# A change to a kernel

A Trainium2 kernel in Tile for eight cores. Each change is traced through the code before it is run; then its result is given, and at the end why.

## The inputs

From the reference program:

~~~python
D_MODEL = 2048
BATCH = 1
SEQ = 256
DEPTH = 1
GRID_W = 64
MEM_LEN = 256
ATT_HEAD_DIM = 128
ATT_WIDTH = D_MODEL // 2
ATT_HEADS = ATT_WIDTH // ATT_HEAD_DIM
ATT_KV_HEADS = 2
Q_BLOCK = 128
ROPE_THETA = 10000.0
ML_WIDTH = D_MODEL - ATT_WIDTH
ML_HEADS = 4
ML_V_DIM = ML_WIDTH // ML_HEADS
ML_QK_DIM = ML_V_DIM // 2
ML_CHUNK = 64
MIX_WIDTH = ATT_WIDTH + ML_WIDTH
IN_SPLITS = (ATT_WIDTH, ATT_KV_HEADS * ATT_HEAD_DIM, ATT_KV_HEADS * ATT_HEAD_DIM,
             ML_HEADS * ML_QK_DIM, ML_HEADS * ML_QK_DIM, ML_WIDTH, ML_WIDTH,
             2 * ML_HEADS, 2 * ML_HEADS)
IN_TOTAL = sum(IN_SPLITS)
XA_HEADS = 4
XA_HEAD_DIM = D_MODEL // XA_HEADS
PEER_HEADS = 8
PEER_NKEYS = 128
PEER_EXPERTS = PEER_NKEYS * PEER_NKEYS
PEER_TOPK = 16
PEER_QDIM = 256
PEER_BLOCK = 128
ALPHA = (2.0 * DEPTH) ** 0.25
BETA = (8.0 * DEPTH) ** -0.25
LN_EPS = 1e-5
RMS_EPS = 1e-6
kernel_name = "hybrid_attn_mlstm_peer_encoder"
_first_inputs = setup_float32
~~~

The reference program's inputs, by name, type and shape, before any split over the cores:

~~~text
x: bfloat16 [1, 256, 2048]
mem: bfloat16 [1, 256, 2048]
w_in: bfloat16 [1, 2048, 4624]
b_igate: bfloat16 [1, 2, 4]
b_fgate: bfloat16 [1, 2, 4]
att_q_norm: bfloat16 [1, 128]
att_k_norm: bfloat16 [1, 128]
ml_norm: bfloat16 [1, 1024]
w_out: bfloat16 [1, 2048, 2048]
ln1_g: bfloat16 [1, 2048]
ln1_b: bfloat16 [1, 2048]
xa_wq: bfloat16 [1, 2048, 2048]
xa_wk: bfloat16 [1, 2048, 2048]
xa_wv: bfloat16 [1, 2048, 2048]
xa_wo: bfloat16 [1, 2048, 2048]
ln2_g: bfloat16 [1, 2048]
ln2_b: bfloat16 [1, 2048]
peer_wq: bfloat16 [1, 2048, 2048]
peer_subkeys: bfloat16 [1, 8, 2, 128, 128]
peer_u: bfloat16 [1, 16384, 2048]
peer_v: bfloat16 [1, 16384, 2048]
ln3_g: bfloat16 [1, 2048]
ln3_b: bfloat16 [1, 2048]
~~~

## The kernel

This version passes the check below. Parts that the changes do not touch are left out, as marked.

~~~python
import numpy as np
import concourse.bass as bass
from concourse import mybir
ACT = mybir.ActivationFunctionType
ALU = mybir.AluOpType
AX = mybir.AxisListType
BF = mybir.dt.bfloat16
F32 = mybir.dt.float32
U32 = mybir.dt.uint32
ALPHA = float(2.0 ** 0.25)
RG = [list(range(8))]
_dump = None
# ... lines 13 to 56 left out
def kernel(tc, ins, outs):
    nc = tc.nc
    V, S, G, T, D = nc.vector, nc.scalar, nc.gpsimd, nc.tensor, nc.sync
    out = outs[0]
    def dump(name, ap):
        if _dump is not None:
            _dump(nc, name, ap)
# ... lines 64 to 71 stand in the diff
            t = psm.tile([128, 512], F32, tag="mm", name="mm")
            return t
        def trp():
            return pst.tile([128, 4, 128], BF, tag="tr", name="tr")
        cur = [32768]
        def et(name, shape, dt=F32):
            n = 1
            for d_ in shape[1:]:
                n *= d_
            n = (n * (2 if dt == BF else 4) + 31) // 32 * 32
            t = big.tile(shape, dt, name=name, offset=cur[0])
            cur[0] += n
            assert cur[0] <= 65536
            return t
        class Ring:
            def __init__(self, name, shape, dt, n):
                self.ts = [et("%s%d" % (name, i), shape, dt) for i in range(n)]
# ... lines 89 to 92 left out
        E0 = 65536
        W0 = E0 + 49152
        S0, S1, S2, S3, S4, S5, S7 = 131584, 139776, 147968, 156160, 164352, 172544, 180800
# ... lines 96 to 100 left out
        cse = et("cse", [128, cnp.shape[1] - nlate])
        def C(k, lo=0, hi=None):
            o, w = co[k]
            hi = w if hi is None else hi
# ... lines 105 to 118 stand in the diff
        gb = sm.tile([128, 16], BF, name="gb")
        A_.dma_start(out=gb[:, 0:8], in_=ins["b_igate"][0].rearrange("a b -> (a b)").unsqueeze(0).to_broadcast([128, 8]))
        A_.dma_start(out=gb[:, 8:16], in_=ins["b_fgate"][0].rearrange("a b -> (a b)").unsqueeze(0).to_broadcast([128, 8]))
        A_.dma_start(out=cse[:], in_=cdram[:, nlate:])
        qkn = sm.tile([128, 2, 128], BF, name="qkn")
        A_.dma_start(out=qkn[:, 0, :], in_=ins["att_q_norm"][0:1, :].to_broadcast([128, 128]))
        A_.dma_start(out=qkn[:, 1, :], in_=ins["att_k_norm"][0:1, :].to_broadcast([128, 128]))
        prow = sm.tile([72, 128], BF, name="prow")
        for n, k in enumerate(["ln1_g", "ln1_b", "ln2_g", "ln2_b"]):
            A_.dma_start(out=prow[16 * n:16 * n + 16, :], in_=ins[k][0, :].rearrange("(c p) -> c p", p=128))
        A_.dma_start(out=prow[64:72, :], in_=ins["ml_norm"][0, :].rearrange("(c p) -> c p", p=128))
        wslice(w_att[:, :, 0:128], pid * 128, 128)
        wslice(w_att[:, :, 128:256], 1024 + (pid // 4) * 128, 128)
# ... lines 132 to 168 stand in the diff
        V.tensor_copy(out=iotab[:], in_=C("iota"))
        selb = sm.tile([128, 64], BF, name="selb")
        V.tensor_copy(out=selb[:], in_=C("sel"))
        onesf = sm.tile([128, 128], F32, name="onesf")
        V.memset(onesf[:], 1.0)
        onesb = sm.tile([128, 128], BF, name="onesb")
        V.memset(onesb[:], 1.0)
        eps5 = sm.tile([128, 1], F32, name="eps5")
# ... lines 177 to 193 stand in the diff
        dgR = Ring("dg", [128, 2, 2, 128], F32, 1)
        daR = Ring("da", [128, 256], F32, 2)
        WtR = Ring("Wt", [128, 256], BF, 4)
        hmR = Ring("hm", [128, 256], F32, 2)
        jkR = Ring("jk", [128, 256], BF, 2)
        mlbR = Ring("mlb", [128, 128], BF, 2)
# ... lines 200 to 205 stand in the diff
        gi = et("gi", [128, 2, 2])
        pgt = mm()
        for j in range(2):
            for k in range(16):
                T.matmul(pgt[:, 16 * j:16 * j + 16], lhsT=xT[:, k, j * 128:(j + 1) * 128], rhs=w_g[:, k, :], start=(k == 0), stop=(k == 15))
        V.tensor_tensor(out=gall[:], in0=pgt[:, 0:32].rearrange("p (j g) -> p j g", j=2), in1=gb[:].unsqueeze(1).to_broadcast([128, 2, 16]), op=ALU.add)
        V.tensor_copy(out=gi[:], in_=gall[:, :, bass.ds(hd, 2, step=4)])
        V.tensor_copy(out=lsg[:], in_=gall[:, :, bass.ds(hd + 8, 2, step=4)])
        V.scalar_tensor_tensor(out=lse[:], in0=lsg[:], scalar=-1.0, in1=lsg[:], op0=ALU.mult, op1=ALU.max)
# ... lines 215 to 220 stand in the diff
        for (j, d, terms) in seqs:
            o = pf[:, 2 * j + d:2 * j + d + 1]
            for n, (w, jj) in enumerate(terms):
                T.matmul(o, lhsT=(C(w) if w else onesf[:]), rhs=lf(jj, d), start=(n == 0), stop=(n == len(terms) - 1))
        Fc = tile_tmp("Fc", [128, 2, 2])
        V.tensor_copy(out=Fc[:], in_=pf[:, 0:4].rearrange("p (a b) -> p a b", a=2))
        gg = tile_tmp("gg", [128, 2, 2])
        V.tensor_tensor(out=gg[:], in0=gi[:], in1=Fc[:], op=ALU.subtract)
        dg = dgR()
# ... lines 230 to 235 stand in the diff
        cm = tile_tmp("cm", [128, 2, 2])
        junk = tile_tmp("junk", [128, 256])
        for j in range(2):
            for d in range(2):
                if d == 0:
                    lo, hi, mk = (0, 128, C("mf", 128, 256)) if j == 0 else (0, 256, C("mf"))
                else:
                    lo, hi, mk = (0, 256, C("mb")) if j == 0 else (128, 256, C("mb", 0, 128))
                V.tensor_tensor_reduce(out=junk[:, 0:hi - lo], in0=grow[:, d * 256 + lo:d * 256 + hi], in1=mk,
                                       scale=1.0, scalar=0.0, op0=ALU.add, op1=ALU.max, accum_out=cm[:, j, d:d + 1])
        flo = tile_tmp("flo", [128, 2, 2])
        V.tensor_tensor(out=flo[:], in0=Fc[:], in1=cm[:], op=ALU.add)
        S.activation(out=flo[:], in_=flo[:], func=ACT.Exp, scale=-1.0)
        dg2 = dgR()
# ... lines 250 to 271 stand in the diff
            for a in range(2):
                V.scalar_tensor_tensor(out=qk[:, j, a, :], in0=pa[j][:, a * 128:(a + 1) * 128], scalar=ssq[:, 2 * j + a:2 * j + a + 1],
                                       in1=qkn[:, a, :], op0=ALU.mult, op1=ALU.mult)
        rot = et("rot", [128, 2, 2, 128], F32)
        qkb = et("qkb", [128, 2, 2, 128], BF)
        aT = [et("aqT", [128, 2, 128], BF), et("akT", [128, 2, 128], BF)]
        for j in range(2):
            cosj = C("cos", j * 128, (j + 1) * 128)
            sinj = C("sin", j * 128, (j + 1) * 128)
            qv = qk[:, j].rearrange("p a (h r f) -> p a h r f", h=2, r=2)
            rv = rot[:, j].rearrange("p a (h r f) -> p a h r f", h=2, r=2)
            sv = sinj.rearrange("p (h r f) -> p h r f", h=2, r=2)
            for r in range(2):
                V.tensor_tensor(out=rv[:, :, :, r, :], in0=qv[:, :, :, 1 - r, :],
# ... lines 286 to 301 stand in the diff
            V.reduce_max(out=nmax[:, j:j + 1], in_=ps[:, 0:256], axis=AX.X)
            V.tensor_scalar(out=nmax[:, j:j + 1], in0=nmax[:, j:j + 1], scalar1=-sc_att, scalar2=None, op0=ALU.mult)
            pr = prR()
            S.activation(out=pr[:], in_=ps[:, 0:256], func=ACT.Exp, scale=sc_att, bias=nmax[:, j:j + 1], accum_out=rsum[:, j:j + 1])
# ... lines 306 to 344 stand in the diff
        Wt = {}
        for d, sc, lo, hi, mk in [(0, 0, 0, 256, C("mb")), (0, 1, 128, 256, C("mb", 0, 128)),
                                  (1, 0, 0, 128, C("mf", 128, 256)), (1, 1, 0, 256, C("mf"))]:
            da = daR()
            V.tensor_tensor(out=da[:, lo:hi], in0=mk, in1=crow[:, d * 256 + lo:d * 256 + hi], op=ALU.subtract)
            S.activation(out=da[:, lo:hi], in_=da[:, lo:hi], func=ACT.Exp, bias=gg[:, sc, d:d + 1])
# ... lines 351 to 356 stand in the diff
            for d in range(2):
                p = mm()
                scs = [0, 1] if (d == 0) == (j == 1) else [j]
                for n, sc in enumerate(scs):
                    T.matmul(p[:, 0:257], lhsT=Wt[(d, sc)][:, j * 128:(j + 1) * 128], rhs=vaug[:, sc, 0:257],
# ... lines 362 to 366 left out
        msq = tile_tmp("msq", [128, 2])
        mlp = trp()
        for j in range(2):
            hm = hmR()
            V.tensor_scalar(out=hm[:], in0=pn[(j, 0)][:, 0:256], scalar1=rden[:, j, 0:1], scalar2=None, op0=ALU.mult)
            V.scalar_tensor_tensor(out=hm[:], in0=pn[(j, 1)][:, 0:256], scalar=rden[:, j, 1:2], in1=hm[:], op0=ALU.mult, op1=ALU.add)
            jk = jkR()
            S.activation(out=jk[:], in_=hm[:], func=ACT.Square, accum_out=msq[:, j:j + 1])
# ... lines 375 to 381 stand in the diff
        with tc.collective(replica_groups=RG, shared_outs=[cat[:]], sems=2) as cc:
            for a in range(2):
# ... lines 384 to 389 stand in the diff
            sq = sm.tile([128, 2, 256], BF, name="sq" + name, tag="r1", bufs=2)
            V.tensor_tensor(out=sq[:], in0=zs[:], in1=zs[:], op=ALU.mult)
            pz = mm()
            for a, src in enumerate((zs, sq)):
                for m in range(2):
                    T.matmul(pz[0:1, a * 256:(a + 1) * 256], lhsT=onesb[:, 0:1], rhs=src[:, m, :], start=(m == 0), stop=(m == 1))
            stp = sm.tile([1, 512], F32, name="stp" + name, tag="stp")
            V.tensor_copy(out=stp[:], in_=pz[0:1, :])
            with tc.collective(replica_groups=RG, shared_outs=[zT[:], st8[:]], sems=2) as cc:
                n0 = cc.remote_dma_broadcast_einops(zT[:], zs[:].rearrange("p a b -> p (a b)"), remote_sem=cc.sems[0], repeat="R p f -> S p R f")
                n1 = cc.remote_dma_broadcast_einops(st8[:], stp[:], remote_sem=cc.sems[1], repeat="R p f -> S (R p) f")
                cc.wait_inc(cc.sems[0], n0, acquire=[zT[:]])
                cc.wait_inc(cc.sems[1], n1, acquire=[st8[:]])
            return zT[:].rearrange("p r (m t) -> p (r m) t", m=2), st8
        def col_stats(st8, name):
            pc = mm()
# ... lines 406 to 412 left out
            V.tensor_tensor(out=cs[:, :, 3:4], in0=cs[:, :, 3:4], in1=cs[:, :, 0:1], op=ALU.add)
            S.activation(out=cs[:, :, 1:2], in_=cs[:, :, 3:4], func=ACT.Ln, scale=-1.0, bias=eps5[:])
            S.activation(out=cs[:, :, 1:2], in_=cs[:, :, 1:2], func=ACT.Exp, scale=-0.5)
            return cs
        def row_stats(st8, name, dt):
            pr_ = mm()
            T.matmul(pr_[:], lhsT=onesf[0:8, :], rhs=st8[:], start=True, stop=True)
            rs = bt("rs1", [128, 2, 256], S1 + 4096, F32) if name == "1" else sm.tile([128, 2, 256], dt, name="rs" + name)
# ... lines 421 to 424 left out
            V.scalar_tensor_tensor(out=vr[:], in0=pr_[:, 256:512], scalar=1.0 / 2048, in1=vr[:], op0=ALU.mult, op1=ALU.subtract)
            S.activation(out=vr[:], in_=vr[:], func=ACT.Ln, bias=eps5[:])
            S.activation(out=rs[:, 1, :], in_=vr[:], func=ACT.Exp, scale=-0.5)
# ... lines 428 to 466 stand in the diff
            T.matmul(p[:, 0:256], lhsT=onesb[:], rhs=PZ[:, k, 0:256], start=(k == 0), stop=(k == 15))
# ... lines 468 to 509 stand in the diff
        cs1 = col_stats(st81, "1")
        st = sm.tile([128, 4], F32, name="st1")
        V.tensor_copy(out=st[:], in_=cs1[:, bass.ds(half, 1), :].rearrange("p a b -> p (a b)"))
        sx = sm.tile([128, 256], F32, name="sx", tag="mfr")
        V.scalar_tensor_tensor(out=sx[:], in0=c12[:, 0, :], scalar=st[:, 2:3], in1=px[:, 0:256], op0=ALU.mult, op1=ALU.add)
        V.scalar_tensor_tensor(out=sx[:], in0=sx[:], scalar=st[:, 1:2], in1=c12[:, 1, :], op0=ALU.mult, op1=ALU.add)
        xm = sm.tile([128, 2], F32, name="xm")
        V.reduce_max(out=xm[:, 0:1], in_=sx[:], axis=AX.X)
        V.tensor_scalar(out=xm[:, 0:1], in0=xm[:, 0:1], scalar1=-1.0, scalar2=None, op0=ALU.mult)
        S.activation(out=sx[:], in_=sx[:], func=ACT.Exp, bias=xm[:, 0:1], accum_out=xm[:, 1:2])
# ... lines 520 to 525 stand in the diff
        pxs = sm.tile([128, 256], BF, name="pxs")
        V.tensor_copy(out=pxs[:], in_=tp[:, 0:2, :].rearrange("p a b -> p (a b)"))
        pxT = bt("pxT", [128, 8, 256], E0 + 28672)
        with tc.collective(replica_groups=RG, shared_outs=[pxT[:]], sems=1) as cc:
            (r,) = cc.sems
            n = cc.remote_dma_broadcast_einops(pxT[:], pxs[:], remote_sem=r, repeat="R p f -> S p R f")
            cc.wait_inc(r, n, acquire=[pxT[:]])
        rs1 = row_stats(st81, "1", F32)
        ax1 = bt("ax1", [128, 2, 256], S1 + 2048, F32)
        V.tensor_tensor(out=ax1[:], in0=z1s[:], in1=rs1[:, 0, :].unsqueeze(1).to_broadcast([128, 2, 256]), op=ALU.subtract)
        V.tensor_tensor(out=ax1[:], in0=ax1[:], in1=rs1[:, 1, :].unsqueeze(1).to_broadcast([128, 2, 256]), op=ALU.mult)
        for m in range(2):
            V.tensor_scalar(out=ax1[:, m, :], in0=ax1[:, m, :], scalar1=g1o[:, m:m + 1], scalar2=g1o[:, 2 + m:3 + m], op0=ALU.mult, op1=ALU.add)
        z2s = bt("z2s", [128, 2, 256], 0)
        p = mm()
        for m in range(2):
            for h in range(4):
                for mc in range(2):
                    T.matmul(p[:, m * 256:(m + 1) * 256], lhsT=Vp[:, 2 * h + mc, m * 128:(m + 1) * 128],
                             rhs=pxT[:, 2 * h:2 * h + 2, mc * 128:(mc + 1) * 128], start=(h == 0 and mc == 0), stop=(h == 3 and mc == 1))
            V.tensor_tensor(out=z2s[:, m, :], in0=ax1[:, m, :], in1=p[:, m * 256:(m + 1) * 256], op=ALU.add)
        dump("z2s", z2s[:])
        z2v, st82 = send_z(z2s, S2, "2")
# ... lines 549 to 556 stand in the diff
            for k in range(16):
                T.matmul(p[:, 0:256], lhsT=z2v[:, k, j * 128:(j + 1) * 128], rhs=Wp[:, k, :], start=(k == 0), stop=(k == 15))
            pss.append(p)
        rs2 = row_stats(st82, "2", BF)
        cs2 = col_stats(st82, "2")
        x2T = bt("x2T", [128, 16, 256], S3)
        for k4 in range(4):
            xv = x2T[:, 4 * k4:4 * k4 + 4, :]
            V.tensor_tensor(out=xv, in0=z2v[:, 4 * k4:4 * k4 + 4, :], in1=rs2[:, 0, :].unsqueeze(1).to_broadcast([128, 4, 256]), op=ALU.subtract)
            V.tensor_tensor(out=xv, in0=xv, in1=rs2[:, 1, :].unsqueeze(1).to_broadcast([128, 4, 256]), op=ALU.mult)
            for k in range(4 * k4, 4 * k4 + 4):
                S.activation(out=x2T[:, k, :], in_=x2T[:, k, :], func=ACT.Identity, scale=lnT[:, 32 + k:33 + k], bias=lnT[:, 48 + k:49 + k])
        x2o = sm.tile([128, 16, 32], BF, name="x2o")
        V.tensor_scalar(out=x2o[:], in0=x2T[:, :, bass.ds(pid * 32, 32)], scalar1=ALPHA, scalar2=None, op0=ALU.mult)
        iotaE = bt("iotaE", [128, 128, 32], E0 + 16384)
        G.tensor_copy(out=iotaE[:], in_=iotab[:].unsqueeze(2).to_broadcast([128, 128, 32]))
        pack = sm.tile([128, 2, 48], BF, name="pack")
        for j in range(2):
            gcur = [E0 + j * 8192 // 2]
            def gt(name, shape, dt=F32):
                n = 4
                for d_ in shape[1:]:
# ... lines 579 to 609 left out
            S.activation(out=gx[:, 0:16], in_=bs[:], func=ACT.Exp, bias=gx[:, 16:17], accum_out=gx[:, 17:18])
# ... lines 611 to 620 left out
            for c in range(2):
                eq = bt("eq%d%d" % (j, c), [128, 16, 16], E0 + 8192 + 2048 + 1024 * (2 * j + c), F32)
                X = V
                X.tensor_tensor(out=eq[:], in0=abf[:, c, :].unsqueeze(2).to_broadcast([128, 16, 16]),
                                in1=C("iota", 0, 16).unsqueeze(1).to_broadcast([128, 16, 16]), op=ALU.is_equal)
                X.tensor_tensor(out=eq[:], in0=eq[:], in1=tif[:, c, :].unsqueeze(1).to_broadcast([128, 16, 16]), op=ALU.mult)
# ... lines 627 to 632 stand in the diff
        pks = sm.tile([48, 256], BF, name="pks")
        V.tensor_copy(out=pks[:], in_=tp[0:48, 0:2, :].rearrange("p a b -> p (a b)"))
        ijg = sm.tile([128, 3, 32], BF, name="ijg")
        with tc.collective(replica_groups=RG, shared_outs=[ijg[:]], sems=1) as cc:
            (r,) = cc.sems
            n = 0
# ... lines 639 to 644 stand in the diff
        bc = lambda y, lo, hi: ijg[:, y, :].unsqueeze(1).to_broadcast([128, hi - lo, 32])
        V.tensor_tensor(out=OI[:], in0=iotaE[:], in1=bc(0, 0, 128), op=ALU.is_equal)
        V.tensor_tensor(out=OI[:], in0=OI[:], in1=bc(2, 0, 128), op=ALU.mult)
        V.tensor_tensor(out=OJ[:], in0=iotaE[:], in1=bc(1, 0, 128), op=ALU.is_equal)
        for t4 in range(8):
            pg = mm()
# ... lines 651 to 654 left out
            S.activation(out=gv, in_=pg[:].rearrange("p (t i) -> p t i", t=4), func=ACT.Copy)
        Gr = bt("Gr", [128, 8, 512], E0 + 8192)
        with tc.collective(replica_groups=RG, shared_outs=[Gr[:]], sems=1) as cc:
            (r,) = cc.sems
# ... lines 659 to 675 stand in the diff
            A_.dma_start(out=l3[32 * q:32 * q + 32, 1, :], in_=ins["ln3_b"][0:1, q * 512:(q + 1) * 512].to_broadcast([32, 512]))
        for i in range(16):
            V.tensor_tensor(out=aTt[:, i].rearrange("p b s q -> p s b q"), in0=Hg[:, i, :].rearrange("p (s b q) -> p s b q", s=8, b=2),
                            in1=Gr[:, :, i * 32:(i + 1) * 32].rearrange("p s (b q) -> p s b q", b=2), op=ALU.mult)
        dump("aTt", aTt[:].rearrange("p i b s q -> p i (b s q)"))
        pfin = mm()
        rcv = []
        for db in range(4):
            part = bt("part%d" % db, [128, 2, 512], S3 + 2048 * db, BF)
            for b in range(2):
                p = mm()
                for i in range(16):
                    T.matmul(p[:], lhsT=aTt[:, i, b].rearrange("p s q -> p (s q)"), rhs=vsl[(db, i)], start=(i == 0), stop=(i == 15))
                if b == 0:
                    S.activation(out=part[:, b, :], in_=p[:], func=ACT.Copy)
                else:
                    V.tensor_copy(out=part[:, b, :], in_=p[:])
            rc = bt("rc%d" % db, [128, 2, 512], S2 + 2048 * db)
            with tc.collective(replica_groups=RG, shared_outs=[rc[:]], sems=1) as cc:
                (r,) = cc.sems
                n = cc.remote_dma_broadcast_einops(rc[:], part[:], remote_sem=r, rearrange="R (S q) b c -> S (R q) b c")
                cc.wait_inc(r, n, acquire=[rc[:]])
            rcv.append(rc)
        for db in range(4):
# ... lines 700 to 707 left out
        V.bn_stats(out=bn[:], in_=pfin[:])
        mv = sm.tile([128, 4], F32, name="mv")
        V.bn_aggr(out=mv[:, 0:2], in_=bn[:])
        V.tensor_tensor(out=mv[:, 2:3], in0=mv[:, 0:1], in1=mv[:, 0:1], op=ALU.mult)
        V.tensor_tensor(out=mv[:, 1:2], in0=mv[:, 1:2], in1=mv[:, 2:3], op=ALU.add)
# ... lines 713 to 715 left out
        V.tensor_copy(out=f3[:, 0:2], in_=pz[:, 0:2])
        V.tensor_tensor(out=f3[:, 2:3], in0=f3[:, 0:1], in1=f3[:, 0:1], op=ALU.mult)
        V.tensor_tensor(out=f3[:, 1:2], in0=f3[:, 1:2], in1=f3[:, 2:3], op=ALU.subtract)
        S.activation(out=f3[:, 1:2], in_=f3[:, 1:2], func=ACT.Ln, bias=eps5[:])
        S.activation(out=f3[:, 1:2], in_=f3[:, 1:2], func=ACT.Exp, scale=-0.5)
        fo = bt("fo", [128, 512], S4, F32)
        V.tensor_scalar(out=fo[:], in0=pfin[:], scalar1=f3[:, 0:1], scalar2=f3[:, 1:2], op0=ALU.subtract, op1=ALU.mult)
        V.tensor_tensor(out=fo[:], in0=fo[:], in1=l3[:, 0, :], op=ALU.mult)
        fob = bt("fob", [128, 512], S4 + 2048, BF)
        V.tensor_tensor(out=fob[:], in0=fo[:], in1=l3[:, 1, :], op=ALU.add)
        fr = bt("fr", [128, 2, 8, 256], 0)
        with tc.collective(replica_groups=RG, shared_outs=[fr[:]], sems=2) as cc:
            for a in range(2):
                n = cc.remote_dma_broadcast_einops(fr[:, a], fob[:, a * 256:(a + 1) * 256], remote_sem=cc.sems[a], repeat="R p f -> S p R f")
            for a in range(2):
                cc.wait_inc(cc.sems[a], n, acquire=[fr[:, a]])
# ... lines 732 to 734 left out
~~~

## The check

Each version is built for the chip and then run in the instruction-level simulator with its race detector on. The run must end, and the outputs must be finite and agree with the reference within bounds. A version can fail by a data race, a semaphore race, a deadlock, NaN or inf, wrong values, a read of memory that it has not written, or a refusal by the build. The simulator fills memory that was never written with NaN and refuses most reads of bytes that still belong to an earlier tile. Tile gives a tile its slot at its first write; tiles of one tag take their slots in the order in which the code first writes them, while other ready work may be reordered; a deadlock over slots is found when the kernel is built. The race detector takes semaphore waits and drains, with what follows from them, as order. Queue order serves between TensorE's matmuls and transposes, except in the row-tile case below; on another engine it does not order a compute instruction's write after an earlier compute instruction's read, whatever the distance. It also counts as data races, when nothing orders them, two engines on one PSUM bank and 32-partition quadrant, reads included; two matmuls from different row tiles of one tiling mode into one bank and quadrant; and two Pool instructions in which different Q7 cores both read or both write the same 16 partitions, the cores being counted from each operand's start partition. A wait on an engine's compute instruction covers its earlier compute instructions. Most reads of SBUF or PSUM bytes last written under another tensor's name are refused, padding included.

## Change 1, to the kernel above

~~~diff
--- before.py
+++ after.py
@@ -64,8 +64,15 @@
     pid = nc.partition_id(engines=[mybir.EngineType.SP, mybir.EngineType.DVE, mybir.EngineType.PE])
     with tc.sbuf_pool(name="big", bufs=1) as big, tc.sbuf_pool(name="small", bufs=1) as sm, \
             tc.psum_pool(name="mm", bufs=6) as psm, tc.psum_pool(name="tr", bufs=2) as pst, \
-            tc.manual_schedule(engines={mybir.EngineType.SP}):
+            tc.manual_schedule(engines={mybir.EngineType.SP, mybir.EngineType.PE}):
         S.preload_act_table_set("natural_log_exp_and_others")
+        hist = []
+        def ld(out, in_, tr=False, window=3):
+            ins_ = (D.dma_start_transpose if tr else D.dma_start)(out=out, in_=in_)
+            if len(hist) >= window:
+                tc.add_manual_dep(ins_.ins, hist[-window].ins.name,
+                                  mybir.DependencyInfo(mybir.DependencyClass.Sync, mybir.DependencyReason.DATA), reason="load window")
+            hist.append(ins_)
         def bt(name, shape, off, dt=BF):
             return big.tile(shape, dt, name=name, offset=off)
         def mm(n=512, p=128):
@@ -105,14 +112,14 @@
             return cst[:, o + lo:o + hi] if o < nlate else cse[:, o - nlate + lo:o - nlate + hi]
         A_ = nc.scalar
         xT = bt("xT", [128, 16, 256], S0)
-        D.dma_start_transpose(out=xT[:], in_=ins["x"][0, :, :])
+        ld(xT[:], ins["x"][0, :, :], tr=True)
         w_ml = bt("w_ml", [128, 16, 384], E0)
         w_qk = bt("w_qk", [128, 16, 256], E0 + 12288)
         w_att = bt("w_att", [128, 16, 384], E0 + 20480)
         w_g = sm.tile([128, 16, 16], BF, name="w_g")
         win = ins["w_in"]
         def wslice(dst, off, n):
-            D.dma_start(out=dst, in_=win[0, :, bass.ds(off, n)].rearrange("(c p) d -> p c d", p=128))
+            ld(dst, win[0, :, bass.ds(off, n)].rearrange("(c p) d -> p c d", p=128))
         hd = pid // 2
         A_.dma_start(out=w_g[:], in_=win[0, :, 4608:4624].rearrange("(c p) d -> p c d", p=128))
         A_.dma_start(out=cst[:], in_=cdram[:, 0:nlate])
@@ -132,37 +139,20 @@
         wslice(w_att[:, :, 256:384], 1280 + (pid // 4) * 128, 128)
         wslice(w_qk[:, :, 0:128], 1536 + hd * 128, 128)
         wslice(w_qk[:, :, 128:256], 2048 + hd * 128, 128)
-        wslice(w_ml[:, :, 0:128], 2560 + pid * 128, 128)
-        wslice(w_ml[:, :, 128:256], 2560 + (hd * 2 + 1 - pid % 2) * 128, 128)
+        wslice(w_ml[:, :, 0:256], 2560 + hd * 256, 256)
         wslice(w_ml[:, :, 256:384], 3584 + pid * 128, 128)
         w_out = bt("w_out", [128, 16, 256], S2)
-        D.dma_start(out=w_out[:], in_=ins["w_out"][0].rearrange("(c p) d -> p c d", p=128))
+        ld(w_out[:], ins["w_out"][0].rearrange("(c p) d -> p c d", p=128))
         memT = bt("memT", [128, 16, 256], S1)
-        D.dma_start_transpose(out=memT[:], in_=ins["mem"][0, :, :])
-        wk = bt("wk", [128, 16, 512], E0 + 32768)
+        ld(memT[:], ins["mem"][0, :, :], tr=True)
+        wk = [bt("wk%d" % q, [128, 4, 512], E0 + 32768 + 4096 * q) for q in range(4)]
         wkv = ins["xa_wk"][0].rearrange("(c p) d -> p c d", p=128)
+        for q in range(4):
+            ld(wk[q][:], wkv[:, 4 * q:4 * q + 4, :])
+        wv = bt("wv", [128, 16, 256], S3)
+        wvv = ins["xa_wv"][0].rearrange("(c p) d -> p c d", p=128)
         for q in range(2):
-            D.dma_start(out=wk[:, 8 * q:8 * q + 8, :], in_=wkv[:, 8 * q:8 * q + 8, :])
-        wqT = bt("wqT", [128, 4, 2048], W0)
-        for q in range(2):
-            D.dma_start_transpose(out=wqT[:, :, q * 1024:(q + 1) * 1024], in_=ins["xa_wq"][0, q * 1024:(q + 1) * 1024, :])
-        wv = bt("wv", [128, 16, 256], S3)
-        D.dma_start(out=wv[:], in_=ins["xa_wv"][0].rearrange("(c p) d -> p c d", p=128))
-        wo = bt("wo", [128, 16, 256], S4)
-        D.dma_start(out=wo[:], in_=ins["xa_wo"][0].rearrange("(c p) d -> p c d", p=128))
-        pwq = bt("pwq", [128, 16, 256], S5)
-        D.dma_start(out=pwq[:], in_=ins["peer_wq"][0].rearrange("(c p) d -> p c d", p=128))
-        subk = sm.tile([128, 2, 128], BF, name="subk")
-        D.dma_start(out=subk[:], in_=ins["peer_subkeys"][0, 0].rearrange("c k q -> k c q"))
-        vsl = {}
-        VB = [W0, E0 + 32768, E0 + 16384, E0]
-        def load_v(db):
-            for q in range(4):
-                t = bt("v%d_%d" % (db, q), [128, 4, 512], VB[db] + 4096 * q)
-                D.dma_start(out=t[:], in_=ins["peer_v"][0, q * 512:(q + 1) * 512, db * 512:(db + 1) * 512].rearrange("(i p) d -> p i d", p=128))
-                for a in range(4):
-                    vsl[(db, 4 * q + a)] = t[:, a, :]
-        load_v(0)
+            ld(wv[:, 8 * q:8 * q + 8, :], wvv[:, 8 * q:8 * q + 8, :])
         identb = sm.tile([128, 128], BF, name="identb")
         V.tensor_copy(out=identb[:], in_=C("ident"))
         iotab = sm.tile([128, 128], BF, name="iotab")
@@ -177,17 +167,6 @@
         V.memset(eps5[:], 1e-5)
         eps6 = sm.tile([128, 1], F32, name="eps6")
         V.memset(eps6[:], 1e-6)
-        lnp = trp()
-        T.transpose(lnp[:].rearrange("p a b -> p (a b)")[:, 0:72], prow[:], identb[0:72, 0:72])
-        lnT = sm.tile([128, 72], F32, name="lnT")
-        V.tensor_copy(out=lnT[:], in_=lnp[:].rearrange("p a b -> p (a b)")[:, 0:72])
-        lnTb = sm.tile([128, 72], BF, name="lnTb")
-        V.tensor_copy(out=lnTb[:], in_=lnT[:])
-        g1o = sm.tile([128, 4], F32, name="g1o")
-        V.tensor_scalar(out=g1o[:, 0:2], in0=lnT[:, bass.ds(pid * 2, 2)], scalar1=ALPHA, scalar2=None, op0=ALU.mult)
-        V.tensor_scalar(out=g1o[:, 2:4], in0=lnT[:, bass.ds(pid * 2 + 16, 2)], scalar1=ALPHA, scalar2=None, op0=ALU.mult)
-        mlno = sm.tile([128, 1], F32, name="mlno")
-        V.tensor_copy(out=mlno[:], in_=lnT[:, bass.ds(pid + 64, 1)])
         xo = sm.tile([128, 2, 256], BF, name="xo")
         V.tensor_copy(out=xo[:], in_=xT[:, bass.ds(pid * 2, 2), :])
         tile_tmp = et
@@ -200,6 +179,7 @@
         prR = Ring("pr", [128, 256], F32, 2)
         pbR = Ring("pb", [128, 256], BF, 2)
         x1s = sm.tile([128, 2, 256], BF, name="x1s")
+        half = pid % 2
         gall = et("gall", [128, 2, 16])
         lsg = et("lsg", [128, 2, 2])
         lse = et("lse", [128, 2, 2])
@@ -215,6 +195,20 @@
         S.activation(out=lse[:], in_=lse[:], func=ACT.Exp, scale=-1.0)
         S.activation(out=lse[:], in_=lse[:], func=ACT.Ln, bias=1.0)
         V.scalar_tensor_tensor(out=lsg[:], in0=lsg[:], scalar=0.0, in1=lse[:], op0=ALU.min, op1=ALU.subtract)
+        qk = et("qk", [128, 2, 2, 128], F32)
+        ssq = tile_tmp("ssq", [128, 4])
+        vat = et("vat", [128, 2, 128], BF)
+        pa = [mm(), mm()]
+        def att_proj(a):
+            for j in range(2):
+                for k in range(16):
+                    T.matmul(pa[j][:, a * 128:(a + 1) * 128], lhsT=xT[:, k, j * 128:(j + 1) * 128], rhs=w_att[:, k, a * 128:(a + 1) * 128], start=(k == 0), stop=(k == 15))
+                if a < 2:
+                    jk = jkR()
+                    S.activation(out=jk[:, 0:128], in_=pa[j][:, a * 128:(a + 1) * 128], func=ACT.Square, accum_out=ssq[:, 2 * j + a:2 * j + a + 1])
+                else:
+                    S.activation(out=vat[:, j, :], in_=pa[j][:, 256:384], func=ACT.Copy)
+        att_proj(0)
         pf = mm()
         lf = lambda j, d: lsg[:, j, d:d + 1]
         seqs = [(0, 0, [("ge", 0)]), (1, 0, [("ge", 1), (None, 0)]), (1, 1, [("le", 1)]), (0, 1, [("le", 0), (None, 1)])]
@@ -230,6 +224,7 @@
         for d in range(2):
             for j in range(2):
                 V.tensor_scalar(out=dg[:, d, j, :], in0=C("ident"), scalar1=gg[:, j, d:d + 1], scalar2=None, op0=ALU.mult)
+        att_proj(1)
         grow = mm()
         for d in range(2):
             T.matmul(grow[:, d * 256:(d + 1) * 256], lhsT=onesf[:], rhs=dg[:, d].rearrange("p a b -> p (a b)"), start=True, stop=True)
@@ -250,22 +245,10 @@
         for d in range(2):
             for j in range(2):
                 V.tensor_scalar(out=dg2[:, d, j, :], in0=C("ident"), scalar1=cm[:, j, d:d + 1], scalar2=None, op0=ALU.mult)
+        att_proj(2)
         crow = mm()
         for d in range(2):
             T.matmul(crow[:, d * 256:(d + 1) * 256], lhsT=onesf[:], rhs=dg2[:, d].rearrange("p a b -> p (a b)"), start=True, stop=True)
-        qk = et("qk", [128, 2, 2, 128], F32)
-        ssq = tile_tmp("ssq", [128, 4])
-        vat = et("vat", [128, 2, 128], BF)
-        pa = []
-        for j in range(2):
-            p = mm()
-            for k in range(16):
-                T.matmul(p[:, 0:384], lhsT=xT[:, k, j * 128:(j + 1) * 128], rhs=w_att[:, k, :], start=(k == 0), stop=(k == 15))
-            for a in range(2):
-                jk = jkR()
-                S.activation(out=jk[:, 0:128], in_=p[:, a * 128:(a + 1) * 128], func=ACT.Square, accum_out=ssq[:, 2 * j + a:2 * j + a + 1])
-            S.activation(out=vat[:, j, :], in_=p[:, 256:384], func=ACT.Copy)
-            pa.append(p)
         S.activation(out=ssq[:], in_=ssq[:], func=ACT.Ln, scale=1.0 / 128, bias=eps6[:])
         S.activation(out=ssq[:], in_=ssq[:], func=ACT.Exp, scale=-0.5)
         for j in range(2):
@@ -286,16 +269,37 @@
                                 in1=sv[:, :, r, :].unsqueeze(1).to_broadcast([128, 2, 2, 32]), op=ALU.mult)
             V.tensor_tensor(out=qk[:, j], in0=qk[:, j], in1=cosj.unsqueeze(1).to_broadcast([128, 2, 128]), op=ALU.mult)
             V.tensor_tensor(out=qkb[:, j], in0=qk[:, j], in1=rot[:, j], op=ALU.add)
+        lnp = trp()
+        T.transpose(lnp[:].rearrange("p a b -> p (a b)")[:, 0:72], prow[:], identb[0:72, 0:72])
+        lnT = sm.tile([128, 72], F32, name="lnT")
+        V.tensor_copy(out=lnT[:], in_=lnp[:].rearrange("p a b -> p (a b)")[:, 0:72])
+        lnTb = sm.tile([128, 72], BF, name="lnTb")
+        V.tensor_copy(out=lnTb[:], in_=lnT[:])
+        g1o = sm.tile([128, 4], F32, name="g1o")
+        V.tensor_scalar(out=g1o[:, 0:2], in0=lnT[:, bass.ds(pid * 2, 2)], scalar1=ALPHA, scalar2=None, op0=ALU.mult)
+        V.tensor_scalar(out=g1o[:, 2:4], in0=lnT[:, bass.ds(pid * 2 + 16, 2)], scalar1=ALPHA, scalar2=None, op0=ALU.mult)
+        mlno = sm.tile([128, 1], F32, name="mlno")
+        V.tensor_copy(out=mlno[:], in_=lnT[:, bass.ds(pid + 64, 1)])
+        qTs = et("qTs", [128, 256], BF)
+        kTs = et("kTs", [128, 256], BF)
+        pq = mm()
+        for k in range(16):
+            T.matmul(pq[:, 0:256], lhsT=w_qk[:, k, 0:128], rhs=xT[:, k, :], start=(k == 0), stop=(k == 15))
+        S.activation(out=qTs[:], in_=pq[:, 0:256], func=ACT.Copy)
         for a in range(2):
             tp = trp()
             for j in range(2):
                 T.transpose(tp[:, j, :], qkb[:, j, a, :], identb[:])
             V.tensor_copy(out=aT[a][:], in_=tp[:, 0:2, :])
+        pk = mm()
+        for k in range(16):
+            T.matmul(pk[:, 0:256], lhsT=w_qk[:, k, 128:256], rhs=xT[:, k, :], start=(k == 0), stop=(k == 15))
+        S.activation(out=kTs[:], in_=pk[:, 0:256], func=ACT.Copy, scale=float(128 ** -0.5))
         sc_att = float(128 ** -0.5)
         nmax = tile_tmp("nmax", [128, 2])
         rsum = tile_tmp("rsum", [128, 2])
         pT = et("pT", [128, 2, 2, 128], BF)
-        tpp = trp()
+        pbs = []
         for j in range(2):
             ps = mm()
             T.matmul(ps[:, 0:256], lhsT=aT[0][:, j, :], rhs=aT[1][:].rearrange("p a b -> p (a b)"), start=True, stop=True)
@@ -306,39 +310,7 @@
             V.reciprocal(out=rsum[:, j:j + 1], in_=rsum[:, j:j + 1])
             pb = pbR()
             V.tensor_scalar(out=pb[:], in0=pr[:], scalar1=rsum[:, j:j + 1], scalar2=None, op0=ALU.mult)
-            for kc in range(2):
-                T.transpose(tpp[:, kc * 2 + j, :], pb[:, kc * 128:(kc + 1) * 128], identb[:])
-        V.tensor_copy(out=pT[:].rearrange("p a b c -> p (a b) c"), in_=tpp[:])
-        po = mm()
-        for kc in range(2):
-            T.matmul(po[:, 0:256], lhsT=vat[:, kc, :], rhs=pT[:, kc].rearrange("p a b -> p (a b)"), start=(kc == 0), stop=(kc == 1))
-        V.tensor_copy(out=x1s[:, 0, :], in_=po[:, 0:256])
-        dump("x1s", x1s[:])
-        qTs = et("qTs", [128, 256], BF)
-        kTs = et("kTs", [128, 256], BF)
-        pq = mm()
-        for k in range(16):
-            T.matmul(pq[:, 0:256], lhsT=w_qk[:, k, 0:128], rhs=xT[:, k, :], start=(k == 0), stop=(k == 15))
-        S.activation(out=qTs[:], in_=pq[:, 0:256], func=ACT.Copy)
-        pk = mm()
-        for k in range(16):
-            T.matmul(pk[:, 0:256], lhsT=w_qk[:, k, 128:256], rhs=xT[:, k, :], start=(k == 0), stop=(k == 15))
-        S.activation(out=kTs[:], in_=pk[:, 0:256], func=ACT.Copy, scale=float(128 ** -0.5))
-        vaug = et("vaug", [128, 2, 258], BF)
-        V.memset(vaug[:, :, 256:258], 1.0)
-        lsm = et("lsm", [128, 2, 128])
-        for j in range(2):
-            pm = mm()
-            for k in range(16):
-                T.matmul(pm[:, 0:384], lhsT=xT[:, k, j * 128:(j + 1) * 128], rhs=w_ml[:, k, :], start=(k == 0), stop=(k == 15))
-            V.tensor_copy(out=lsm[:, j, :], in_=pm[:, 256:384])
-            S.activation(out=vaug[:, j, 0:256], in_=pm[:, 0:256], func=ACT.Copy)
-        sig = et("sig", [128, 2, 128])
-        V.scalar_tensor_tensor(out=sig[:], in0=lsm[:], scalar=-1.0, in1=lsm[:], op0=ALU.mult, op1=ALU.max)
-        S.activation(out=sig[:], in_=sig[:], func=ACT.Exp, scale=-1.0)
-        S.activation(out=sig[:], in_=sig[:], func=ACT.Ln, bias=1.0)
-        V.scalar_tensor_tensor(out=lsm[:], in0=lsm[:], scalar=0.0, in1=sig[:], op0=ALU.min, op1=ALU.subtract)
-        S.activation(out=sig[:], in_=lsm[:], func=ACT.Exp)
+            pbs.append(pb)
         pS = mm()
         for sc in range(2):
             T.matmul(pS[:, sc * 256:(sc + 1) * 256], lhsT=kTs[:, sc * 128:(sc + 1) * 128], rhs=qTs[:], start=True, stop=True)
@@ -351,6 +323,35 @@
             w = WtR()
             V.tensor_tensor(out=w[:, lo:hi], in0=da[:, lo:hi], in1=pS[:, sc * 256 + lo:sc * 256 + hi], op=ALU.mult)
             Wt[(d, sc)] = w
+        vaug = et("vaug", [128, 2, 258], BF)
+        V.memset(vaug[:, :, 256:258], 1.0)
+        for j in range(2):
+            pm = mm()
+            for k in range(16):
+                T.matmul(pm[:, 0:256], lhsT=xT[:, k, j * 128:(j + 1) * 128], rhs=w_ml[:, k, 0:256], start=(k == 0), stop=(k == 15))
+            S.activation(out=vaug[:, j, 0:256], in_=pm[:, 0:256], func=ACT.Copy)
+        tpp = trp()
+        for j in range(2):
+            for kc in range(2):
+                T.transpose(tpp[:, kc * 2 + j, :], pbs[j][:, kc * 128:(kc + 1) * 128], identb[:])
+        V.tensor_copy(out=pT[:].rearrange("p a b c -> p (a b) c"), in_=tpp[:])
+        sig = et("sig", [128, 2, 128])
+        lsm = et("lsm", [128, 2, 128])
+        pmo = mm()
+        for j in range(2):
+            for k in range(16):
+                T.matmul(pmo[:, j * 128:(j + 1) * 128], lhsT=xT[:, k, j * 128:(j + 1) * 128], rhs=w_ml[:, k, 256:384], start=(k == 0), stop=(k == 15))
+        V.tensor_copy(out=lsm[:].rearrange("p a b -> p (a b)"), in_=pmo[:, 0:256])
+        V.scalar_tensor_tensor(out=sig[:], in0=lsm[:], scalar=-1.0, in1=lsm[:], op0=ALU.mult, op1=ALU.max)
+        S.activation(out=sig[:], in_=sig[:], func=ACT.Exp, scale=-1.0)
+        S.activation(out=sig[:], in_=sig[:], func=ACT.Ln, bias=1.0)
+        V.scalar_tensor_tensor(out=lsm[:], in0=lsm[:], scalar=0.0, in1=sig[:], op0=ALU.min, op1=ALU.subtract)
+        S.activation(out=sig[:], in_=lsm[:], func=ACT.Exp)
+        po = mm()
+        for kc in range(2):
+            T.matmul(po[:, 0:256], lhsT=vat[:, kc, :], rhs=pT[:, kc].rearrange("p a b -> p (a b)"), start=(kc == 0), stop=(kc == 1))
+        V.tensor_copy(out=x1s[:, 0, :], in_=po[:, 0:256])
+        dump("x1s", x1s[:])
         rden = tile_tmp("rden", [128, 2, 2])
         pn = {}
         for j in range(2):
@@ -375,7 +376,7 @@
             S.activation(out=msq[:, j:j + 1], in_=msq[:, j:j + 1], func=ACT.Ln, scale=1.0 / 256, bias=eps6[:])
             S.activation(out=msq[:, j:j + 1], in_=msq[:, j:j + 1], func=ACT.Exp, scale=-0.5)
             mlb = mlbR()
-            V.scalar_tensor_tensor(out=mlb[:], in0=hm[:, 0:128], scalar=msq[:, j:j + 1], in1=sig[:, j, :], op0=ALU.mult, op1=ALU.mult)
+            V.scalar_tensor_tensor(out=mlb[:], in0=hm[:, bass.ds(half * 128, 128)], scalar=msq[:, j:j + 1], in1=sig[:, j, :], op0=ALU.mult, op1=ALU.mult)
             T.transpose(mlp[:, j, :], mlb[:], identb[:])
         V.tensor_scalar(out=x1s[:, 1, :], in0=mlp[:, 0:2, :].rearrange("p a b -> p (a b)"), scalar1=mlno[:], scalar2=None, op0=ALU.mult)
         cat = bt("cat", [128, 2, 8, 256], S7)
@@ -384,6 +385,34 @@
                 n = cc.remote_dma_broadcast_einops(cat[:, a], x1s[:, a, :], remote_sem=cc.sems[a], repeat="R p f -> S p R f")
             for a in range(2):
                 cc.wait_inc(cc.sems[a], n, acquire=[cat[:, a]])
+        wqT = []
+        def load_wq(lo, hi):
+          for q in range(lo, hi):
+            t = bt("wqT%d" % q, [128, 4, 512], W0 + 4096 * q)
+            ld(t[:], ins["xa_wq"][0, q * 512:(q + 1) * 512, :], tr=True)
+            wqT.append(t)
+        load_wq(0, 2)
+        kT = bt("kT", [128, 4, 256], E0 + 28672)
+        pkt = [mm() for _ in range(4)]
+        def kt_part(lo, hi):
+            for k in range(lo, hi):
+                for m in range(4):
+                    T.matmul(pkt[m][:, 0:256], lhsT=wk[k // 4][:, k % 4, m * 128:(m + 1) * 128], rhs=memT[:, k, :], start=(k == 0), stop=(k == 15))
+        kt_part(0, 16)
+        for m in range(4):
+            S.activation(out=kT[:, m, :], in_=pkt[m][:, 0:256], func=ACT.Copy, scale=float(512 ** -0.5))
+        vTs = bt("vTs", [128, 2, 256], S3 + 0) if False else sm.tile([128, 2, 256], BF, name="vTs")
+        pv = mm()
+        for m in range(2):
+            for k in range(16):
+                T.matmul(pv[:, m * 256:(m + 1) * 256], lhsT=wv[:, k, m * 128:(m + 1) * 128], rhs=memT[:, k, :], start=(k == 0), stop=(k == 15))
+        S.activation(out=vTs[:].rearrange("p a b -> p (a b)"), in_=pv[:], func=ACT.Copy)
+        vTa = bt("vTa", [128, 8, 512], E0)
+        with tc.collective(replica_groups=RG, shared_outs=[vTa[:]], sems=1) as cc:
+            (r,) = cc.sems
+            n = cc.remote_dma_broadcast_einops(vTa[:], vTs[:].rearrange("p a b -> p (a b)"), remote_sem=r, repeat="R p f -> S p R f")
+            cc.wait_inc(r, n, acquire=[vTa[:]])
+        load_wq(2, 4)
         def send_z(zs, off, name):
             zT = bt("zT" + name, [128, 8, 512], off)
             st8 = sm.tile([8, 512], F32, name="st8" + name, tag="st8")
@@ -428,39 +457,41 @@
             V.tensor_copy(out=rs[:, 0, :], in_=mf_[:])
             return rs
         z1s = sm.tile([128, 2, 256], BF, name="z1s", tag="r1", bufs=2)
-        p = mm()
+        py = [mm(), mm()]
+        for k in range(16):
+            for m in range(2):
+                T.matmul(py[m][:, 0:256], lhsT=w_out[:, k, m * 128:(m + 1) * 128], rhs=cat[:, k // 8, k % 8, :], start=(k == 0), stop=(k == 15))
         for m in range(2):
-            for k in range(16):
-                T.matmul(p[:, m * 256:(m + 1) * 256], lhsT=w_out[:, k, m * 128:(m + 1) * 128],
-                         rhs=cat[:, k // 8, k % 8, :], start=(k == 0), stop=(k == 15))
-            V.scalar_tensor_tensor(out=z1s[:, m, :], in0=xo[:, m, :], scalar=ALPHA, in1=p[:, m * 256:(m + 1) * 256], op0=ALU.mult, op1=ALU.add)
+            V.scalar_tensor_tensor(out=z1s[:, m, :], in0=xo[:, m, :], scalar=ALPHA, in1=py[m][:, 0:256], op0=ALU.mult, op1=ALU.add)
         dump("z1s", z1s[:])
         z1v, st81 = send_z(z1s, S0, "1")
-        vTs = sm.tile([128, 2, 256], BF, name="vTs", tag="r1", bufs=2)
-        pv = mm()
-        for m in range(2):
-            for k in range(16):
-                T.matmul(pv[:, m * 256:(m + 1) * 256], lhsT=wv[:, k, m * 128:(m + 1) * 128], rhs=memT[:, k, :], start=(k == 0), stop=(k == 15))
-        S.activation(out=vTs[:].rearrange("p a b -> p (a b)"), in_=pv[:], func=ACT.Copy)
-        vTa = bt("vTa", [128, 8, 512], E0)
-        with tc.collective(replica_groups=RG, shared_outs=[vTa[:]], sems=1) as cc:
-            (r,) = cc.sems
-            n = cc.remote_dma_broadcast_einops(vTa[:], vTs[:].rearrange("p a b -> p (a b)"), remote_sem=r, repeat="R p f -> S p R f")
-            cc.wait_inc(r, n, acquire=[vTa[:]])
-        kT = bt("kT", [128, 4, 256], E0 + 28672)
-        for m in range(4):
-            p = mm()
-            for k in range(16):
-                T.matmul(p[:, 0:256], lhsT=wk[:, k, m * 128:(m + 1) * 128], rhs=memT[:, k, :], start=(k == 0), stop=(k == 15))
-            S.activation(out=kT[:, m, :], in_=p[:, 0:256], func=ACT.Copy, scale=float(512 ** -0.5))
+        wo = bt("wo", [128, 16, 256], S4)
+        wov = ins["xa_wo"][0].rearrange("(c p) d -> p c d", p=128)
+        for q in range(2):
+            ld(wo[:, 8 * q:8 * q + 8, :], wov[:, 8 * q:8 * q + 8, :])
+        pwq = bt("pwq", [128, 16, 256], S5)
+        pwqv = ins["peer_wq"][0].rearrange("(c p) d -> p c d", p=128)
+        for q in range(2):
+            ld(pwq[:, 8 * q:8 * q + 8, :], pwqv[:, 8 * q:8 * q + 8, :])
+        subk = sm.tile([128, 2, 128], BF, name="subk")
+        ld(subk[:], ins["peer_subkeys"][0, 0].rearrange("c k q -> k c q"))
+        vsl = {}
+        VB = [W0, E0 + 32768, E0 + 16384, E0]
+        def load_v(db):
+            for q in range(4):
+                t = bt("v%d_%d" % (db, q), [128, 4, 512], VB[db] + 4096 * q)
+                ld(t[:], ins["peer_v"][0, q * 512:(q + 1) * 512, db * 512:(db + 1) * 512].rearrange("(i p) d -> p i d", p=128))
+                for a in range(4):
+                    vsl[(db, 4 * q + a)] = t[:, a, :]
+        load_v(0)
         PZ = bt("PZ", [128, 16, 256], E0 + 32768)
         Pr = bt("Pr", [128, 16, 256], E0 + 16384)
         for k in range(16):
             p = mm()
             for m in range(4):
-                T.matmul(p[:, 0:256], lhsT=wqT[:, m, k * 128:(k + 1) * 128], rhs=kT[:, m, :], start=(m == 0), stop=(m == 3))
+                T.matmul(p[:, 0:256], lhsT=wqT[k // 4][:, m, (k % 4) * 128:(k % 4 + 1) * 128], rhs=kT[:, m, :], start=(m == 0), stop=(m == 3))
             S.activation(out=Pr[:, k, :], in_=p[:, 0:256], func=ACT.Copy)
-            V.tensor_scalar(out=PZ[:, k, 0:256], in0=p[:, 0:256], scalar1=lnT[:, k:k + 1], scalar2=None, op0=ALU.mult)
+            V.tensor_scalar(out=PZ[:, k, :], in0=p[:, 0:256], scalar1=lnT[:, k:k + 1], scalar2=None, op0=ALU.mult)
         c12 = bt("c12", [128, 2, 256], S1, F32)
         p = mm()
         for k in range(16):
@@ -468,42 +499,6 @@
         for k in range(16):
             T.matmul(p[:, 256:512], lhsT=lnTb[:, 16 + k:17 + k].to_broadcast([128, 128]), rhs=Pr[:, k, :], start=(k == 0), stop=(k == 15))
         V.tensor_copy(out=c12[:].rearrange("p a b -> p (a b)"), in_=p[:])
-        subT = sm.tile([128, 2, 128], BF, name="subT")
-        tp = trp()
-        for c in range(2):
-            T.transpose(tp[:, c, :], subk[:, c, :], identb[:])
-        V.tensor_copy(out=subT[:], in_=tp[:, 0:2, :])
-        pwT = bt("pwT", [128, 2, 16, 128], E0 + 8192)
-        for c in range(2):
-            for k4 in range(4):
-                tp = trp()
-                for kk in range(4):
-                    T.transpose(tp[:, kk, :], pwq[:, k4 * 4 + kk, c * 128:(c + 1) * 128], identb[:])
-                V.tensor_copy(out=pwT[:, c, k4 * 4:(k4 + 1) * 4, :], in_=tp[:])
-        Wp = bt("Wp", [128, 16, 256], S5)
-        Wr = bt("Wr", [128, 16, 256], E0 + 16384)
-        for k in range(16):
-            p = mm()
-            for c in range(2):
-                T.matmul(p[:, c * 128:(c + 1) * 128], lhsT=pwT[:, c, k, :], rhs=subT[:, c, :], start=True, stop=True)
-            S.activation(out=Wr[:, k, :], in_=p[:, 0:256], func=ACT.Copy)
-            V.tensor_scalar(out=Wp[:, k, :], in0=p[:, 0:256], scalar1=lnT[:, 32 + k:33 + k], scalar2=None, op0=ALU.mult)
-        d12 = sm.tile([128, 2, 256], F32, name="d12")
-        p = mm()
-        for k in range(16):
-            T.matmul(p[:, 0:256], lhsT=onesb[:], rhs=Wp[:, k, :], start=(k == 0), stop=(k == 15))
-        for k in range(16):
-            T.matmul(p[:, 256:512], lhsT=lnTb[:, 48 + k:49 + k].to_broadcast([128, 128]), rhs=Wr[:, k, :], start=(k == 0), stop=(k == 15))
-        V.tensor_copy(out=d12[:].rearrange("p a b -> p (a b)"), in_=p[:])
-        Vp = bt("Vp", [128, 8, 256], E0 + 24576)
-        for h in range(4):
-            for mc in range(2):
-                p = mm()
-                for q in range(4):
-                    T.matmul(p[:, 0:256], lhsT=vTa[:].rearrange("p r (m t) -> p (r m) t", m=2)[:, 4 * h + q, mc * 128:(mc + 1) * 128],
-                             rhs=wo[:, 4 * h + q, :], start=(q == 0), stop=(q == 3))
-                S.activation(out=Vp[:, 2 * h + mc, :], in_=p[:, 0:256], func=ACT.Copy)
-        half = pid % 2
         px = mm()
         for k in range(16):
             T.matmul(px[:, 0:256], lhsT=z1v[:, k, bass.ds(half * 128, 128)], rhs=PZ[:, k, :], start=(k == 0), stop=(k == 15))
@@ -520,6 +515,14 @@
         V.reciprocal(out=xm[:, 1:2], in_=xm[:, 1:2])
         sxb = sm.tile([128, 256], BF, name="sxb")
         V.tensor_scalar(out=sxb[:], in0=sx[:], scalar1=xm[:, 1:2], scalar2=None, op0=ALU.mult)
+        Vp = bt("Vp", [128, 8, 256], E0 + 24576)
+        for h in range(4):
+            for mc in range(2):
+                p = mm()
+                for q in range(4):
+                    T.matmul(p[:, 0:256], lhsT=vTa[:].rearrange("p r (m t) -> p (r m) t", m=2)[:, 4 * h + q, mc * 128:(mc + 1) * 128],
+                             rhs=wo[:, 4 * h + q, :], start=(q == 0), stop=(q == 3))
+                S.activation(out=Vp[:, 2 * h + mc, :], in_=p[:, 0:256], func=ACT.Copy)
         tp = trp()
         for mc in range(2):
             T.transpose(tp[:, mc, :], sxb[:, mc * 128:(mc + 1) * 128], identb[:])
@@ -549,8 +552,36 @@
         uT = []
         for i in range(16):
             t = bt("u%d" % i, [128, 16, 128], 4096 * i)
-            D.dma_start_transpose(out=t[:], in_=ins["peer_u"][0, i * 128:(i + 1) * 128, :])
+            ld(t[:], ins["peer_u"][0, i * 128:(i + 1) * 128, :], tr=True)
             uT.append(t)
+        load_v(1)
+        subT = sm.tile([128, 2, 128], BF, name="subT")
+        tp = trp()
+        for c in range(2):
+            T.transpose(tp[:, c, :], subk[:, c, :], identb[:])
+        V.tensor_copy(out=subT[:], in_=tp[:, 0:2, :])
+        pwT = bt("pwT", [128, 2, 16, 128], E0 + 8192)
+        for c in range(2):
+            for k4 in range(4):
+                tp = trp()
+                for kk in range(4):
+                    T.transpose(tp[:, kk, :], pwq[:, k4 * 4 + kk, c * 128:(c + 1) * 128], identb[:])
+                V.tensor_copy(out=pwT[:, c, k4 * 4:(k4 + 1) * 4, :], in_=tp[:])
+        Wp = bt("Wp", [128, 16, 256], S5)
+        Wr = bt("Wr", [128, 16, 256], E0 + 16384)
+        for k in range(16):
+            p = mm()
+            for c in range(2):
+                T.matmul(p[:, c * 128:(c + 1) * 128], lhsT=pwT[:, c, k, :], rhs=subT[:, c, :], start=True, stop=True)
+            S.activation(out=Wr[:, k, :], in_=p[:, 0:256], func=ACT.Copy)
+            V.tensor_scalar(out=Wp[:, k, :], in0=p[:, 0:256], scalar1=lnT[:, 32 + k:33 + k], scalar2=None, op0=ALU.mult)
+        d12 = sm.tile([128, 2, 256], F32, name="d12")
+        p = mm()
+        for k in range(16):
+            T.matmul(p[:, 0:256], lhsT=onesb[:], rhs=Wp[:, k, :], start=(k == 0), stop=(k == 15))
+        for k in range(16):
+            T.matmul(p[:, 256:512], lhsT=lnTb[:, 48 + k:49 + k].to_broadcast([128, 128]), rhs=Wr[:, k, :], start=(k == 0), stop=(k == 15))
+        V.tensor_copy(out=d12[:].rearrange("p a b -> p (a b)"), in_=p[:])
         pss = []
         for j in range(2):
             p = mm()
@@ -627,6 +658,17 @@
                 V.reduce_sum(out=pkf[:, c, :], in_=eq[:], axis=AX.X)
             V.tensor_copy(out=pack[:, j, 0:32], in_=pkf[:].rearrange("p a b -> p (a b)"))
         dump("pack", pack[:])
+        Hg = bt("Hg", [128, 16, 256], S1)
+        aTt = bt("aTt", [128, 16, 2, 8, 16], S0)
+        def u_part(lo, hi):
+            for i2 in range(lo, hi):
+                p = mm()
+                for a in range(2):
+                    i = 2 * i2 + a
+                    for k in range(16):
+                        T.matmul(p[:, a * 256:(a + 1) * 256], lhsT=uT[i][:, k, :], rhs=x2T[:, k, :], start=(k == 0), stop=(k == 15))
+                S.activation(out=Hg[:, 2 * i2:2 * i2 + 2, :].rearrange("p a b -> p (a b)"), in_=p[:], func=ACT.Gelu)
+        u_part(0, 5)
         tp = trp()
         for j in range(2):
             T.transpose(tp[0:48, j, :], pack[:, j, :], identb[:])
@@ -639,6 +681,7 @@
             for y in range(3):
                 n += cc.remote_dma_broadcast_einops(ijg[:, y, :], pks[16 * y:16 * y + 16, :], remote_sem=r, rearrange="R p (S t) -> S (R p) t")
             cc.wait_inc(r, n, acquire=[ijg[:]])
+        u_part(5, 8)
         OJ = bt("OJ", [128, 128, 32], S4)
         OI = bt("OI", [128, 128, 32], S5)
         Gs = bt("Gs", [128, 128, 32], S7)
@@ -659,17 +702,8 @@
             n = cc.remote_dma_broadcast_einops(Gr[:], Gs[:].rearrange("p i t -> p (i t)"), remote_sem=r, rearrange="R p (S f) -> S p R f")
             cc.wait_inc(r, n, acquire=[Gr[:]])
         dump("Gr", Gr[:])
-        Hg = bt("Hg", [128, 16, 256], S1)
-        aTt = bt("aTt", [128, 16, 2, 8, 16], S0)
-        for i2 in range(8):
-            p = mm()
-            for a in range(2):
-                i = 2 * i2 + a
-                for k in range(16):
-                    T.matmul(p[:, a * 256:(a + 1) * 256], lhsT=uT[i][:, k, :], rhs=x2T[:, k, :], start=(k == 0), stop=(k == 15))
-            S.activation(out=Hg[:, 2 * i2:2 * i2 + 2, :].rearrange("p a b -> p (a b)"), in_=p[:], func=ACT.Gelu)
-        for db in range(1, 4):
-            load_v(db)
+        load_v(2)
+        load_v(3)
         l3 = bt("l3", [128, 2, 512], S5)
         for q in range(4):
             A_.dma_start(out=l3[32 * q:32 * q + 32, 0, :], in_=ins["ln3_g"][0:1, q * 512:(q + 1) * 512].to_broadcast([32, 512]))
~~~

### Trace

**Step 1. Hunks in order.**
- PE joins SP in `manual_schedule`. `ld` adds a dependency on the load three earlier.
- `xT` and the `w_att`, `w_qk`, `w_ml` and `w_out` loads go through `ld`. `w_ml[:, :, 0:256]` comes from one slice at `2560 + hd * 256`.
- `wk` becomes four tiles, and `wv` loads in halves. The `wqT`, `wo`, `pwq`, `subk` and `load_v(0)` loads move later.
- The `lnp`/`lnT`/`g1o`/`mlno` block moves behind `qkb`. `half` moves up.
- `att_proj(a)` splits the 384-column projection into three 128-column groups in `pa[0]` and `pa[1]`, interleaved with `pf`, `grow` and `crow`.
- `pq`/`pk`, `pS`, `pm`, `tpp`, `pmo` and `po` are reordered. `hm` is read at `half * 128`.
- After the `cat` collective come `load_wq`, `kT` in four banks, `vTs` (untagged, 1024 bytes) and the `vTa` collective.
- `py` uses two banks. `wo`, `pwq`, `subk` and `load_v(0)` are issued here.
- `Vp` moves behind `sxb`. The `subT`/`pwT`/`Wp`/`d12` block moves behind the `u` loads, and `load_v(1)` precedes it.
- `u_part(0, 5)` and `u_part(5, 8)` surround the `ijg` collective. `load_v(2)` and `load_v(3)` follow `Gr`.

**Step 2. Are the value columns right?** The splits sum to 1024+256+256+512+512 = 2560, so head `hd` owns 2560+256·hd to +256. The old layout put the core's own 128 columns first. They are now in natural order, and own columns start at (pid − 2·hd)·128 = `half * 128`. For pid 5, hd = 2 and half = 1, so own columns are 128:256, which is 2560+640 in `w_in`; the old offset was 2560+5·128, the same. `msq` sums all 256 columns in either order. The gate slice `3584 + pid * 128` is unchanged. `half` is defined before `hm` uses it, and DVE is among the `pid` engines. Values agree.

**Step 3. Accumulation bits in `pa`.** Does `start=True` for a=1 destroy a=0? Under the Trainium skill's PSUM rules a first matmul clears bits over the bank, not data, and the a=0 group has ended by k=15. Columns 0:128 keep their data. ScalarE's Square reads columns of a bank that PE writes next, but they are one tile, whose cross-engine same-bank accesses Tile serializes. `pmo` with j=0 then j=1 is the same case. `pkt` and `py` interleave groups over k, but each group has its own mm tile, hence its own bank.

**Step 4. mm slots (6) with PE in program order.** First writes run `pgt`, `pa0`, `pa1`, `pf`, `grow`, `crow`: six. `pgt` is released by `gall` and `gi`/`lsg` do not hold it. Next come `pq`, `pk`, `ps0`, `ps1`, `pS`. `pq` takes a released slot, since `pgt`, `pf` and `grow` end on Vector work that precedes `crow`. `ps0` needs `aT`, hence `qk`, and the reads that release `pa0`/`pa1` lie in that chain together with `vat`. At `pS` the most that can be held is `crow`, `pq`, `pk`, `ps0`, `ps1`: five, and `pq`/`pk` end on ACT copies. `crow` and `pS` are released by the `da`/`Wt` work, which needs no later PE instruction.
The four `pn` are live together; `pkt` wants four more. `mlp` transposes precede `kt_part` on PE and already need `hm`, the last reader of `pn`. No cycle.
At the end `pss` holds two slots while `u_part` cycles through the rest; each is released by Gelu.

**Step 5. tr slots (2).** The order is `lnp`, two `tp`, `tpp`, `mlp`, and later ones. Each is emptied by a Vector op that waits on no later transpose. `tpp` is complete before `mlp` is first written.

**Step 6. Can SP block on itself?** `load_v(0)` writes W0 = 114688..131072, the bytes of `wqT0..3`, yet stands in the code before the k loop that reads `wqT[k // 4]`. Does it overwrite them? Each `v0_q` must wait for the release of `wqTq`, which depends on all its accessors, later ones included. SP therefore stalls there. The k loop needs only `wqT`, `kT` and `lnT`, none of which needs a later SP load, plus slots. `wo`, `pwq` and `subk` are ahead of the stall too. The next SP work, the `u` loads, is wanted only by `u_part`. The stall ends. `load_v(3)` likewise covers `Gr` (E0+8192..16384) before its read in `aTt`; that product needs `Hg` and `Gr`, no later load.
The window dependency always names an earlier SP load, as its reason and the `hist[-window]` index suggest.

**Step 7. Transposes beside collectives.** Remote writes and crossbar transposes must stay apart. Tile orders transposes against remote sends. `load_wq(0, 2)` stands after the `cat` send, `load_wq(2, 4)` after `vTa`, and the `u` loads after the z2 send. In that order each send needs only earlier loads: `vTs` needs `wv` and `memT`, z1 needs `w_out`. No circle appears across cores either, since all run the same order.

**Step 8. Overlapping SBUF.** `vTa` at E0..E0+8192 covers `w_ml`, last read by `pmo`. `kT` at E0+28672 covers `w_att`, last read by `att_proj(2)`. `PZ` covers `wk`; `Pr` ends at E0+24576, where `Vp` begins. `Wr` replaces `Pr` after `c12`. `iotaE` replaces `Wr` after `d12`. `load_v(1)` spans E0+32768..49152, where only `PZ` lay, last read by `px`. `load_v(2)` spans `iotaE`, `Vp` and `pxT`, all with earlier readers. `Hg` now fills S1 earlier: `c12`, `rs1` and `ax1` end with `z2s`. `x2T` at S3 stays until `u_part(5, 8)`, before `part`. Every new tile is read under its writer's name.

**Step 9. Moved reads and space.** `lnT` is first read after its new place (`g1o`, `mlno`, `PZ`). `wqT[k // 4][:, m, (k % 4) * 128...]` at k=0, 7, 15 picks tiles 0, 1, 3 with columns 0, 384, 384: rows 0, 896, 1920 of `xa_wq`, correct. `et` holds the same shapes in another order. `sm` grows by 1024 bytes for `vTs`; `cst`'s width is in left-out lines, so the total cannot be formed. Tag `r1` now sees `z1s`, `sq1`, `sq2`, and `sq2` follows `ax1`, the last reader of `z1s`.

**Step 10. Weighing.** No printed line yields a fault. The riskiest new access is `load_v(0)` over `wqT` on an in-order SP, closed by the release of `wqT` after the `T.matmul(... lhsT=wqT[k // 4]...)` loop, which needs no later SP load. Some risk stays with PE's manual order and the unseen `sm` sum. The forecast is a pass.

Verdict before the run: it passes the check (chance of passing: 75 in 100).

### Result

The version passed the check.

## Why change 1 passed

A near version deadlocked:

~~~text
concourse.bass_interp.DeadlockException: Deadlock detected!
Tile tr_1187 (needed by I-1188, InstMatmult from kernel.py::569) is waiting for a slot of tag 'tr' (without tag= or offset=, a tile's tag is its name) of pool 'tr' (bufs=2); all of that tag's slots are held by tr_1175, tr_1181.
Tile pwT_1174 (needed by I-1180, InstTensorCopy from kernel.py::570) is waiting for a slot of tag 'offset=73728 bytes=8192 bufs=1 align_bytes=32' of pool 'big' (bufs=1); live tiles on the bytes of that tag's free slots: v3_2_1165, v3_3_1167.
If the tiles on a line above must be live at the same time, raise bufs= for their tag or give some of them another tag.
[cut]
~~~

From that version to this one:

~~~diff
--- before.py
+++ after.py
@@ -555,6 +555,5 @@
             ld(t[:], ins["peer_u"][0, i * 128:(i + 1) * 128, :], tr=True)
             uT.append(t)
-        for db in range(1, 4):
-            load_v(db)
+        load_v(1)
         subT = sm.tile([128, 2, 128], BF, name="subT")
         tp = trp()
@@ -704,4 +703,6 @@
             cc.wait_inc(r, n, acquire=[Gr[:]])
         dump("Gr", Gr[:])
+        load_v(2)
+        load_v(3)
         l3 = bt("l3", [128, 2, 512], S5)
         for q in range(4):
~~~

The change most easily breaks over slots, now that PE as well as SP keeps code order. `pwT` is written at `E0 + 8192`, byte 73728, for 2·16·128·2 = 8192 bytes, up to 81920. `VB[3]` is `E0`, so the third and fourth tiles of `load_v(3)` start at 73728 and 77824 and cover exactly those bytes.

In the near version `load_v` for 1 to 3 stood before the `pwT` block. Its message names `v3_2_1165` and `v3_3_1167` live on the bytes that `pwT_1174` needs. The copy into `pwT` therefore could not empty its `trp()` tile, `tr_1175` and `tr_1181` kept both slots, and the next transpose waited. The leg that closes the cycle is not in the part of the message shown, but the printed code gives it: the v3 tiles are freed only after the `rhs=vsl[(db, i)]` matmuls, which stand later in PE's order.

Here, of these three, only `load_v(1)` precedes the block; it takes 98304 to 114688, where `PZ` (up to 106496) and `wk2` and `wk3` (above it) have their last readers, `px` and `kt_part`, earlier in PE's order. `load_v(2)` and `load_v(3)` follow `dump("Gr", Gr[:])`, after `pwT`, `Wr`, `iotaE` and `Gr` were first written. The rule, from the message and the settled slot behaviour, is that overlapping tiles take bytes by first write.

On a chip. No chip run of this version is shown, and a pass in the simulator leaves that open.

The trace in hindsight. The forecast was right. Step 6 decided it: it set `load_v(3)` against `Gr` and found that the product needs no later load. It missed the closer danger, `pwT` on the same 8192 bytes, so step 10's "riskiest new access is `load_v(0)`" is not where the near version broke.

Step 5 is incomplete: the Vector ops that empty the `pwT` transposes also need the slot of `pwT`.

Step 8 is false in "where only `PZ` lay": `PZ` takes 8192 bytes, so it covers only `wk0` and `wk1`, and the upper half of the range of `load_v(1)` last held `wk2` and `wk3`. Their last reader, `kt_part`, is earlier, so nothing breaks.

The pass settles the `sm` space doubt, which rested on a left-out width, and the doubt about PE's manual order.

To carry over. When TensorE joins the manually ordered engines and prefetches move, compare each prefetched tile's byte range with every tile first written later in the code, and check that the prefetched tile's last reader does not stand behind that later tile's work on TensorE.
